# Shorter reciprocal-square-root chain on negated half-means, reordered closing sums of the seven-product block, and deferral of the last transposed bank in the final norm

A Trainium2 kernel in Tile, reviewed for correctness before it was run.

## The reference

~~~python
import math
import jax, jax.numpy as jnp
from jax import lax
import numpy as np
D_MODEL = 2048
BATCH = 1
SEQ = 256
DEPTH = 2
MEM_LEN = 256
A_WIDTH = D_MODEL // 2
B_WIDTH = D_MODEL - A_WIDTH
DIFF_HEAD_DIM = 64
DIFF_HEADS = B_WIDTH // (2 * DIFF_HEAD_DIM)
CONF_KERNEL = 31
SHORT_KERNEL = 3
C_WIDTH = D_MODEL
X_HEADS = 4
X_HEAD_DIM = D_MODEL // X_HEADS
D_FF = 4 * D_MODEL
Q_BLOCK = 128
EPS = 1e-6
N_EVEN = (DEPTH + 1) // 2
N_ODD = DEPTH // 2
EVEN_IN = 2 * A_WIDTH + 3 * B_WIDTH
ODD_IN = 3 * C_WIDTH
kernel_name = "hybrid_conformer_diffattn_shortconv_trunk"
def rms_norm(x, g):
    x32 = x.astype(jnp.float32)
    y = x32 * lax.rsqrt(jnp.mean(jnp.square(x32), axis=-1, keepdims=True) + EPS)
    return (y * g.astype(jnp.float32)).astype(x.dtype)
def layer_norm(x, g, b):
    x32 = x.astype(jnp.float32)
    mu = jnp.mean(x32, axis=-1, keepdims=True)
    var = jnp.mean(jnp.square(x32 - mu), axis=-1, keepdims=True)
    y = (x32 - mu) * lax.rsqrt(var + EPS)
    return (y * g.astype(jnp.float32) + b.astype(jnp.float32)).astype(x.dtype)
def causal_dwconv(x, w):
    k_len, ch = w.shape
    return lax.conv_general_dilated(
        x, w[:, None, :].astype(x.dtype), window_strides=(1,), padding=[(k_len - 1, 0)],
        dimension_numbers=("NWC", "WIO", "NWC"), feature_group_count=ch)
def diff_attention(q, k, v, lam):
    bn, s_len, h, _, d = q.shape
    nb = s_len // Q_BLOCK
    qb = q.reshape(bn, nb, Q_BLOCK, h, 2, d).transpose(1, 0, 2, 3, 4, 5)
    k_pos = jnp.arange(s_len)
    scale = d ** -0.5
    def block(args):
        q_blk, i = args
        s = jnp.einsum('bqhcd,bkhcd->bhcqk', q_blk, k).astype(jnp.float32) * scale
        q_pos = i * Q_BLOCK + jnp.arange(Q_BLOCK)
        mask = k_pos[None, :] <= q_pos[:, None]
        s = jnp.where(mask, s, -jnp.inf)
        p = jax.nn.softmax(s, axis=-1)
        a = p[:, :, 0] - lam * p[:, :, 1]
        return jnp.einsum('bhqk,bkhe->bqhe', a.astype(v.dtype), v)
    o = lax.map(block, (qb, jnp.arange(nb)))
    return o.transpose(1, 0, 2, 3, 4).reshape(bn, s_len, h, 2 * d)
def even_mixer(h, w_in, conv_w, conv_b, ln_g, ln_b, lq1, lk1, lq2, lk2, subln_g, w_out, lambda_init):
    bn, s_len, _ = h.shape
    z = h @ w_in
    a_val, a_gate, q, k, v = jnp.split(
        z, [A_WIDTH, 2 * A_WIDTH, 2 * A_WIDTH + B_WIDTH, 2 * A_WIDTH + 2 * B_WIDTH], axis=-1)
    a = a_val * jax.nn.sigmoid(a_gate)
    a = causal_dwconv(a, conv_w) + conv_b
    a = jax.nn.silu(layer_norm(a, ln_g, ln_b))
    q = q.reshape(bn, s_len, DIFF_HEADS, 2, DIFF_HEAD_DIM)
    k = k.reshape(bn, s_len, DIFF_HEADS, 2, DIFF_HEAD_DIM)
    v = v.reshape(bn, s_len, DIFF_HEADS, 2 * DIFF_HEAD_DIM)
    f32 = jnp.float32
    lam = (jnp.exp(jnp.sum(lq1.astype(f32) * lk1.astype(f32)))
           - jnp.exp(jnp.sum(lq2.astype(f32) * lk2.astype(f32))) + lambda_init)
    o = diff_attention(q, k, v, lam)
    o = rms_norm(o, subln_g) * (1.0 - lambda_init)
    o = o.reshape(bn, s_len, B_WIDTH)
    return jnp.concatenate([a, o], axis=-1) @ w_out
def odd_mixer(h, w_in, conv_w, w_out):
    z = h @ w_in
    b_gate, c_gate, u = jnp.split(z, 3, axis=-1)
    y = b_gate * causal_dwconv(c_gate * u, conv_w)
    return y @ w_out
def cross_attention(h, mem_n, wq, wk, wv, wo):
    bn, s_len, _ = h.shape
    m_len = mem_n.shape[1]
    q = (h @ wq).reshape(bn, s_len, X_HEADS, X_HEAD_DIM)
    k = (mem_n @ wk).reshape(bn, m_len, X_HEADS, X_HEAD_DIM)
    v = (mem_n @ wv).reshape(bn, m_len, X_HEADS, X_HEAD_DIM)
    s = jnp.einsum('bshd,bmhd->bhsm', q, k).astype(jnp.float32) * (X_HEAD_DIM ** -0.5)
    p = jax.nn.softmax(s, axis=-1)
    o = jnp.einsum('bhsm,bmhd->bshd', p.astype(v.dtype), v).reshape(bn, s_len, D_MODEL)
    return o @ wo
def sq_relu_mlp(h, w1, w2):
    return jnp.square(jax.nn.relu(h @ w1)) @ w2
def setup_inputs(seed: int = 0) -> dict:
    key = jax.random.key(seed)
    ks = iter(jax.random.split(key, 32))
    f32 = jnp.float32
    def dense(shape):
        return jax.random.normal(next(ks), shape, f32) * (shape[-2] ** -0.5)
    def gain(shape):
        return 1.0 + 0.02 * jax.random.normal(next(ks), shape, f32)
    def small(shape, scale=0.02):
        return scale * jax.random.normal(next(ks), shape, f32)
    return {
        "x": jax.random.normal(next(ks), (BATCH, SEQ, D_MODEL), f32),
        "mem": jax.random.normal(next(ks), (BATCH, MEM_LEN, D_MODEL), f32),
        "mem_norm_g": gain((D_MODEL,)),
        "final_norm_g": gain((D_MODEL,)),
        "mix_norm_g": gain((DEPTH, D_MODEL)),
        "xattn_norm_g": gain((DEPTH, D_MODEL)),
        "mlp_norm_g": gain((DEPTH, D_MODEL)),
        "even_w_in": dense((N_EVEN, D_MODEL, EVEN_IN)),
        "conv_a_w": jax.random.normal(next(ks), (N_EVEN, CONF_KERNEL, A_WIDTH), f32) * (CONF_KERNEL ** -0.5),
        "conv_a_b": small((N_EVEN, A_WIDTH)),
        "ln_a_g": gain((N_EVEN, A_WIDTH)),
        "ln_a_b": small((N_EVEN, A_WIDTH)),
        "lambda_q1": small((N_EVEN, DIFF_HEAD_DIM), 0.1),
        "lambda_k1": small((N_EVEN, DIFF_HEAD_DIM), 0.1),
        "lambda_q2": small((N_EVEN, DIFF_HEAD_DIM), 0.1),
        "lambda_k2": small((N_EVEN, DIFF_HEAD_DIM), 0.1),
        "subln_g": gain((N_EVEN, 2 * DIFF_HEAD_DIM)),
        "even_w_out": dense((N_EVEN, D_MODEL, D_MODEL)),
        "odd_w_in": dense((N_ODD, D_MODEL, ODD_IN)),
        "conv_c_w": jax.random.normal(next(ks), (N_ODD, SHORT_KERNEL, C_WIDTH), f32) * (SHORT_KERNEL ** -0.5),
        "odd_w_out": dense((N_ODD, C_WIDTH, D_MODEL)),
        "xq_w": dense((DEPTH, D_MODEL, D_MODEL)),
        "xk_w": dense((DEPTH, D_MODEL, D_MODEL)),
        "xv_w": dense((DEPTH, D_MODEL, D_MODEL)),
        "xo_w": dense((DEPTH, D_MODEL, D_MODEL)),
        "mlp_w1": dense((DEPTH, D_MODEL, D_FF)),
        "mlp_w2": dense((DEPTH, D_FF, D_MODEL)),
    }
def reference(x, mem, mem_norm_g, final_norm_g, mix_norm_g, xattn_norm_g, mlp_norm_g,
              even_w_in, conv_a_w, conv_a_b, ln_a_g, ln_a_b, lambda_q1, lambda_k1,
              lambda_q2, lambda_k2, subln_g, even_w_out, odd_w_in, conv_c_w, odd_w_out,
              xq_w, xk_w, xv_w, xo_w, mlp_w1, mlp_w2):
    mem_n = rms_norm(mem, mem_norm_g)
    for l in range(DEPTH):
        hn = rms_norm(x, mix_norm_g[l])
        if l % 2 == 0:
            e = l // 2
            lambda_init = 0.8 - 0.6 * math.exp(-0.3 * l)
            x = x + even_mixer(hn, even_w_in[e], conv_a_w[e], conv_a_b[e], ln_a_g[e], ln_a_b[e],
                               lambda_q1[e], lambda_k1[e], lambda_q2[e], lambda_k2[e],
                               subln_g[e], even_w_out[e], lambda_init)
        else:
            o = l // 2
            x = x + odd_mixer(hn, odd_w_in[o], conv_c_w[o], odd_w_out[o])
        x = x + cross_attention(rms_norm(x, xattn_norm_g[l]), mem_n,
                                xq_w[l], xk_w[l], xv_w[l], xo_w[l])
        x = x + sq_relu_mlp(rms_norm(x, mlp_norm_g[l]), mlp_w1[l], mlp_w2[l])
    return rms_norm(x, final_norm_g)
_drawn_inputs = setup_inputs
def setup_inputs(seed=0):
    import zlib
    import numpy as np
    out = dict(_drawn_inputs(seed))
    spreads = {}
    factors = {'mem_norm_g': 8.0,
     'final_norm_g': 8.64,
     'xattn_norm_g': 8.0,
     'ln_a_g': 5.048,
     'ln_a_b': 5.844,
     'lambda_q2': 8.0,
     'subln_g': 4.264,
     'mlp_norm_g': 3.345}
    for name, (base, spread) in spreads.items():
        noise = np.random.default_rng([zlib.crc32(name.encode()), seed]).standard_normal(out[name].shape)
        drawn = base * np.exp(spread * noise) if base else spread * noise
        out[name] = __import__('jax').numpy.asarray(drawn.astype(out[name].dtype))
    for name, factor in factors.items():
        out[name] = (out[name] * factor).astype(out[name].dtype)
    return out
~~~

## The kernel before

This version passed the check below.

Parts that the change does not touch are left out, as marked.

~~~python
from contextlib import ExitStack
import numpy as np
import concourse.bass as bass
import concourse.tile as tile
from concourse import mybir
from concourse.masks import make_identity
from concourse._compat import with_exitstack
F32 = mybir.dt.float32
F32R = mybir.dt.float32r
I32 = mybir.dt.int32
AF = mybir.ActivationFunctionType
ALU = mybir.AluOpType
AX = mybir.AxisListType
P = 128
D = 2048
S = 256
NC = D // P
AW = 1024
NA = AW // P
H1 = 8
XH = 4
EPS = 1e-6
LAM0 = 0.2
NEG = -3.0e38
CK = 31
VEC = {}
# ... lines 27 to 34 left out
NV = _n
NG = VEC["conv_a_b"]
@with_exitstack
def trunk(ctx: ExitStack, tc: tile.TileContext, d):
    nc = tc.nc
    T, G = nc.tensor, nc.gpsimd
    inorder = [False]
    class Engine:
        def __init__(self, engine, token):
            self.engine, self.token = engine, token
        def __getattr__(self, name):
# ... lines 46 to 51 left out
    V, A = Engine(nc.vector, "dve"), Engine(nc.scalar, "act")
    head = ctx.enter_context(tc.tile_pool(name="head", bufs=1))
    xpool = ctx.enter_context(tc.tile_pool(name="xpool", bufs=1))
    half = ctx.enter_context(tc.tile_pool(name="half", bufs=13))
    wraw = ctx.enter_context(tc.tile_pool(name="wraw", bufs=4))
    wspl = ctx.enter_context(tc.tile_pool(name="wspl", bufs=3))
    tmp = ctx.enter_context(tc.tile_pool(name="tmp", bufs=2))
    const = ctx.enter_context(tc.tile_pool(name="const", bufs=1))
    small = ctx.enter_context(tc.tile_pool(name="small", bufs=4))
    gvec = head.tile([P, NG], F32, name="gvec")
    mrbc = head.tile([P, S], F32, name="mrbc")
    head.tile([P, 480 - NG - S], F32, name="rest")
    brow = small.tile([P, 2], F32, name="brow", bufs=1)
    small.tile([P, 88], F32, name="even", bufs=1)
    pools = {}
    BUFS = {"att": {"t32": 7, "rb": 3, "sq": 2}, "mlp": {"t32": 2, "rb": 1}}
    def scratch(tag, name, shape=(P, S)):
        return pools[pools["now"]].tile(list(shape), F32, tag=tag, name=name, bufs=BUFS[pools["now"]][tag])
    ps_mm = ctx.enter_context(tc.tile_pool(name="ps_mm", bufs=4, space=bass.MemoryType.PSUM))
    ps_at = ctx.enter_context(tc.tile_pool(name="ps_at", bufs=3, space=bass.MemoryType.PSUM))
    ps_nm = ctx.enter_context(tc.tile_pool(name="ps_nm", bufs=1, space=bass.MemoryType.PSUM))
    def f(ap):
        return ap.bitcast(F32)
    x = xpool.tile([P, NC, S], F32, name="x")
    nc.sync.dma_start(out=gvec, in_=d["vec"][:, :NG])
    vec = const.tile([P, NV - NG], F32, name="vec")
    ident = const.tile([P, P], F32, name="ident")
    make_identity(nc, ident)
    onec = {}
    for n in (2048, 1024, 128):
        onec[n] = const.tile([P, 1], F32, name=f"onec{n}")
        G.memset(onec[n], 1.0 / n)
    idle = half.tile([P, 512], F32R, tag="half", name="idle")
    V.memset(f(idle), 0.0)
    rest = ps_nm.tile([P, 512], F32, tag="nm", name="rest")
    for _ in range(11):
        T.matmul(rest, idle[:, :P], idle, start=True, stop=True)
    zero = small.tile([P, 1], F32, name="zero", bufs=1)
# ... lines 90 to 94 left out
    neglam = const.tile([P, 1], F32, name="neglam")
    subg = const.tile([P, 1], F32, name="subg")
    def load_vec():
# ... lines 98 to 101 left out
        ls = small.tile([P, 2], F32, name="ls", bufs=1)
        V.reduce_sum(out=ls, in_=lp, axis=AX.X)
        le = small.tile([P, 2], F32, name="le", bufs=1)
# ... lines 105 to 108 left out
    GRP = 2
# ... lines 110 to 112 left out
    END = 1 << 30
    background, stages = [], []
    rate, calls, strict = [0], [0], [False]
    def ordered(i, token):
        tc.stamp_issue_order_token(i.ins, token)
    def later(fn, lag=4):
        background.append((calls[0] + lag, fn))
    def stage(delay, fn):
        stages.append((calls[0] + delay, fn))
    def run_later(n, upto):
        while n and background and background[0][0] <= upto:
            background.pop(0)[1]()
            n -= 1
    def run_stages(upto):
        while True:
            due = [e for e in stages if e[0] <= upto]
            if not due:
                return
            stages.remove(due[0])
# ... lines 132 to 140 left out
    def weights(src):
# ... lines 142 to 144 left out
        raw = wraw.tile([P, 1024], F32, tag="raw", name="raw")
        hi = wspl.tile([P, 1024], F32R, tag="whi", name="whi")
        lo = wspl.tile([P, 1024], F32R, tag="wlo", name="wlo", bufs=4)
# ... lines 148 to 162 left out
    def proj_group(srcs, act, order=(0, 1)):
        pp = [ps_mm.tile([P, 512], F32, tag="mm", name="mm") for _ in srcs]
# ... lines 165 to 180 left out
    def proj_long(src, act):
        ps = ps_mm.tile([P, 512], F32, tag="mm", name="mm")
# ... lines 183 to 191 left out
    def proj_rows(src, xh, xl, before=None):
        pp = [ps_mm.tile([P, 512], F32, tag="mm", name="mmr") for _ in range(2)]
        for g in range(8):
# ... lines 195 to 197 left out
            for j in range(2):
                k = g * 2 + j
                w = slice(j * 512, (j + 1) * 512)
                rows = [slice(t * P, (t + 1) * P) for t in range(2)]
                for n, (xx, ww) in enumerate(((xh, hi), (xl, hi), (xh, lo))):
                    for t in range(2):
                        mm(pp[t], xx(k)[:, rows[t]], ww[:, w], start=k == 0 and n == 0, stop=k == NC - 1 and n == 2)
        return pp
    class Act:
        def __init__(self, nch, name):
            self.t = [half.tile([P, 4, 2, S], F32R, tag="half", name=name) for _ in range(nch // 4)]
# ... lines 209 to 228 left out
    def mean_rows(acc, n, pool=None, tag="nm"):
        ps = (pool or ps_nm).tile([P, 512], F32, tag=tag, name="nmr")
        for t in range(2):
            mm(ps[:, t:t + 1], acc[:, t * P:(t + 1) * P], onec[n], start=True, stop=True)
        return ps[:, 0:2]
    def spread(rows):
        ps = ps_nm.tile([P, 512], F32, tag="nm", name="nmb")[:, :S]
        for t in range(2):
            transpose(out=ps[:, t * P:(t + 1) * P], in_=rows[:, t:t + 1].broadcast_to([P, P]), identity=ident)
        return ps
    def rstd_rows(acc, n, pool=None, name="rrow", rows=None, late=None):
        v = small.tile([P, 2], F32, tag="rs_v", name="rs_v")
        V.tensor_scalar(v, mean_rows(acc, n), EPS, None, op0=ALU.add)
        if rows is not None:
            V.scalar_tensor_tensor(v, rows, 1.0 / n, v, op0=ALU.mult, op1=ALU.add)
        if late is not None:
            V.tensor_tensor(v, mean_rows(late, n, ps_mm, "mm"), v, op=ALU.add)
        return rsqrt(v, 2, pool, name)
    def rsqrt(v, w, pool=None, name="rrow"):
        y = (pool or small).tile([P, w], F32, tag=f"{name}{w}", name=name, bufs=4 if w == 2 and not pool else 1)
        V.tensor_scalar(y.bitcast(I32), v.bitcast(I32), -0.5, float(0x5F3759DF), op0=ALU.mult, op1=ALU.add)
        V.tensor_scalar(v, v, -0.5, None, op0=ALU.mult)
        t = small.tile([P, w], F32, tag=f"rs_t{w}", name="rs_t", bufs=2 if w == 2 else 1)
        for _ in range(3):
            V.tensor_tensor(t, y, y, op=ALU.mult)
            V.tensor_tensor(t, t, v, op=ALU.mult)
            V.scalar_tensor_tensor(y, t, 1.5, y, op0=ALU.add, op1=ALU.mult)
        return y
    def to_sbuf(ps, pool=None, name="rb"):
        r = pool.tile([P, S], F32, tag=name, name=name) if pool else scratch("rb", name)
        A.copy(r, ps)
        return r
    def rstd(acc, n, rows=None):
        return to_sbuf(spread(rstd_rows(acc, n, rows=rows)))
    class SumSq:
        def __init__(self):
            self.acc = tmp.tile([P, S], F32, tag="accsq", name="accsq")
            self.first, self.rows = True, None
        def add(self, src):
            if self.first:
                A.activation(self.acc, src, AF.Square)
                self.first = False
                return
            sq = scratch("sq" if pools["now"] == "att" else "t32", "sq")
            A.activation(sq, src, AF.Square)
            V.tensor_tensor(self.acc, self.acc, sq, op=ALU.add)
    def tmp32(name="t32"):
        return scratch("t32", name)
    def residual(k, ps, nxt, ss, gname):
        for i in range(2):
            V.tensor_tensor(x[:, k], x[:, k], ps[:, i * S:(i + 1) * S], op=ALU.add)
        if nxt is not None:
            nxt.put_scaled(k, x[:, k], col(gname, k))
        if ss is not None:
            ss.add(x[:, k])
        if gname == "final_norm_g" and ss is not None:
            A.activation(x[:, k], x[:, k], AF.Copy, scale=col(gname, k))
    def softmax_rows(src, width, scale):
        mx = small.tile([P, 1], F32, tag="mx", name="mx")
        V.reduce_max(out=mx, in_=src, axis=AX.X)
        nm = small.tile([P, 1], F32, tag="nmx", name="nmx")
        V.tensor_scalar(nm, mx, -scale, None, op0=ALU.mult)
        return softmax_from(src, nm, width, scale)
    def softmax_from(src, bias, width, scale):
        p = pools["att"].tile([P, S], F32, tag="pexp", name="pexp", bufs=4)
        sm = small.tile([P, 1], F32, tag="psum", name="psum")
        A.activation(p[:, :width], src, AF.Exp, bias=bias, scale=scale, accum_out=sm)
        inv = small.tile([P, 1], F32, tag="pinv", name="pinv")
# ... lines 297 to 299 left out
    def even_mixer():
        xa, ss = Act(NC, "xn"), SumSq()
        w = d["even_in"]
        mask = pools["att"].tile([P, 2, P], F32, name="mask", bufs=1)
# ... lines 304 to 306 left out
        def load_x(g):
            nc.sync.dma_start(out=x[:, 2 * g:2 * g + 2], in_=d["xT"][:, 2 * g:2 * g + 2])
            for k in (2 * g, 2 * g + 1):
                xa.put_scaled(k, x[:, k], col("mix0", k))
                stage(4, lambda k=k: ss.add(x[:, k]))
            if g == 7:
                stage(6, x_rows)
        rr = {}
        def x_rows():
            rr["col"] = rstd_rows(ss.acc, D, const, "rcol")
            stage(2, x_spread)
        def x_spread():
            rr["bc"] = to_sbuf(spread(rr["col"]))
        vh = half.tile([P, 2, AW], F32R, tag="half", name="vh")
        vl = half.tile([P, 2, AW], F32R, tag="half", name="vl")
# ... lines 322 to 325 left out
        rc, r = rr["col"], rr["bc"]
        for n, pp in enumerate(pps):
            for t in range(2):
                o = slice(n * 512, (n + 1) * 512)
# ... lines 330 to 332 left out
        orig = half.tile([P, H1, S], F32, tag="half", name="orig")
# ... lines 334 to 340 left out
        ov = small.tile([P, 2 * H1], F32, tag="ov", name="ov", bufs=1)
        def scores(h, q, k):
            pr = {}
            banks = [ps_at.tile([P, 512], F32, tag="at", name="sc") for _ in range(2)]
            for t in range(2):
                tq = slice(t * P, (t + 1) * P)
                for c in range(2):
                    e = slice(c * 64, (c + 1) * 64)
                    ks = slice(0, (t + 1) * P)
                    ps = banks[c][:, t * S:t * S + (t + 1) * P]
                    mm(ps, q[e, 0, tq], k[e, 0, ks], start=True, stop=False)
                    mm(ps, q[e, 1, tq], k[e, 0, ks], start=False, stop=False)
                    mm(ps, q[e, 0, tq], k[e, 1, ks], start=False, stop=True)
            for t in range(2):
                wd = (t + 1) * P
                for c in range(2):
                    sc = tmp32("scm")
                    mn = small.tile([P, 1], F32, tag="mx", name="mn")
                    V.tensor_tensor_reduce(
                        out=sc[:, :wd], in0=banks[c][:, t * S:t * S + wd],
                        in1=mask.rearrange("p a b -> p (a b)")[:, S - wd:],
                        scale=1.0, scalar=-NEG, op0=ALU.add, op1=ALU.min, accum_out=mn)
                    pr[t, c] = softmax_from(sc[:, :wd], mn, wd, -1.0)
            for t in range(2):
# ... lines 365 to 368 left out
                V.scalar_tensor_tensor(p0[:, :wd], p0[:, :wd], i0, p1[:, :wd], op0=ALU.mult, op1=ALU.add)
            stage(D1, lambda: turn(h, pr))
        def turn(h, pr):
            pt = ps_at.tile([P, 512], F32, tag="at", name="ptd")
# ... lines 373 to 376 left out
            ahl = pools["att"].tile([P, 2, 512], F32R, tag="pt", name="ahl")
            G.memset(f(ahl[:, :, S:S + P]), 0.0)
            for o, n in ((0, S), (S + P, P)):
                A.copy(ahl[:, 0, o:o + n], pt[:, o:o + n])
                V.tensor_tensor(ahl[:, 1, o:o + n], pt[:, o:o + n], f(ahl[:, 0, o:o + n]), op=ALU.subtract)
            stage(D2, lambda: heads_out(h, ahl))
        def heads_out(h, ahl):
            po = ps_at.tile([P, 512], F32, tag="at", name="po")[:, :S]
            hs = slice(h * P, (h + 1) * P)
            for kt in range(2):
# ... lines 387 to 389 left out
                mm(po, vh[:, kt, hs], ahl[:, 1, o], start=False, stop=kt == 1)
            osq = scratch("sq", "osq")
            A.activation(osq, po, AF.Square)
            A.activation(orig[:, h], po, AF.Copy, scale=subg)
            stage(D3, lambda: head_mean(h, osq))
        def head_mean(h, osq):
            V.tensor_scalar(ov[:, 2 * h:2 * h + 2], mean_rows(osq, P), EPS, None, op0=ALU.add)
            if h == H1 - 1:
                stage(1, heads_norm)
        def heads_norm():
            orow = rsqrt(ov, 2 * H1)
            rr["co"] = Act(H1, "co")
            for h in range(H1):
                stage(3 + 2 * h, lambda h=h: head_norm(h, orow))
        def head_norm(h, orow):
            on = tmp32("on")
            V.tensor_tensor(on, orig[:, h], to_sbuf(spread(orow[:, 2 * h:2 * h + 2])), op=ALU.mult)
            rr["co"].put(h, on)
        def mem_rows():
            mem_r["col"] = rstd_rows(mss.acc, D, const, "mrcol")
            stage(3, mem_spread)
        def mem_spread():
            A.copy(mrbc, spread(mem_r["col"]))
        mem_r["bc"] = mrbc
        def head(h):
# ... lines 415 to 417 left out
            qkt = pools["att"].tile([P, 2, 2, S], F32R, tag="pt", name="dqk")
            q, k = qk(h, qkt[:, 0], "dq", -0.125), qk(H1 + h, qkt[:, 1], "dk", 1.0)
            stage(D0, lambda h=h, q=q, k=k: scores(h, q, k))
        a = half.tile([P, NA, S], F32, tag="half", name="a")
        cv = half.tile([P, NA, S], F32, tag="half", name="cv")
        lsum = pools["att"].tile([P, S], F32, tag="lsum", name="lsum", bufs=1)
        def gated(c):
# ... lines 425 to 431 left out
            def tap(c=c, i=i, j=CK - 1):
                s = CK - 1 - j
                if not s:
                    ordered(V.tensor_scalar(cv[:, c], a[:, c], col("conv_a_w", i + j), col("conv_a_b", c),
                                            op0=ALU.mult, op1=ALU.add), "lo")
# ... lines 437 to 444 left out
            for j in range(CK - 1, -1, -1):
                later(lambda tap=tap, j=j: tap(j=j))
            later(total)
        for n in range(0, NA, GRP):
# ... lines 449 to 456 left out
        def ln_mean():
            rows = small.tile([P, 2], F32, tag="mu", name="mu", bufs=1)
            V.tensor_copy(rows, mean_rows(lsum, AW))
            stage(1, lambda: ln_spread(rows))
        def ln_spread(rows):
            ln["mu"] = to_sbuf(spread(rows))
            ln["ss"] = SumSq()
            for c in range(NA):
                later(lambda c=c: ln_center(c), 1)
            later(ln_rows, 1)
        def ln_center(c):
            V.tensor_tensor(cv[:, c], cv[:, c], ln["mu"], op=ALU.subtract)
            ln["ss"].add(cv[:, c])
        def ln_rows():
            stage(1, ln_rstd)
        def ln_rstd():
            rows = rstd_rows(ln["ss"].acc, AW)
            stage(3, lambda: ln_rspread(rows))
        def ln_rspread(rows):
            ln["r"] = to_sbuf(spread(rows))
            ln["cat"] = Act(NA, "ca")
            for c in range(NA):
                later(lambda c=c: ln_out(c), 1)
        def ln_out(c):
            y = tmp32("lny")
# ... lines 482 to 492 left out
        cat_a, cat_o = ln["cat"], rr["co"]
        nxt, nss = Act(NC, "xn"), SumSq()
        cat = joined(cat_a, cat_o)
        for c, ps in enumerate(proj_group([d["even_out"][c] for c in range(3)], cat, (1, 0))):
            residual(c, ps, nxt, nss, "xat0")
        for c in range(3, NC):
            residual(c, proj_long(d["even_out"][c], cat), nxt, nss, "xat0")
        return nxt, nss, kmem
    def odd_mixer(xa, ss):
        w = d["odd_in"]
        y, m = Act(NC, "y"), Act(NC, "mem")
        begun = [NC, 2 * NC, 0, NC + 1]
        made = dict(zip(begun, proj_group([w[c] for c in begun], xa, (1, 0))))
        r = rstd(ss.acc, D, ss.rows)
        for c in range(NC):
            if c % 2:
# ... lines 509 to 529 left out
    def mem_piece(m, ss, g):
        raw = wraw.tile([P, 1024], F32, tag="raw", name="memraw")
# ... lines 532 to 538 left out
    def cross_keys(l, m):
        keys = [half.tile([P, 2, 4, S], F32, tag="half", name="keys") for _ in range(2)]
# ... lines 541 to 543 left out
        vals = [half.tile([P, 2, 2, 512], F32, tag="half", name="vals") for _ in range(2)]
# ... lines 545 to 548 left out
    def split(src, shape):
        hl = half.tile([P, 2] + shape, F32R, tag="half", name="hl")
# ... lines 551 to 553 left out
    def cross(l, xa, ss, kmem):
# ... lines 555 to 558 left out
        def scores(h, q, k):
            v = split(vals[h // 2][:, h % 2], [2, 512])
            pr = []
            for t in range(2):
                tq = slice(t * P, (t + 1) * P)
                ps = ps_at.tile([P, 512], F32, tag="at", name="sx")[:, :S]
# ... lines 565 to 572 left out
        def turn(h, pr, v):
            pt = ps_at.tile([P, 512], F32, tag="at", name="ptx")
# ... lines 575 to 578 left out
            pb = pools["att"].tile([P, 2, 512], F32R, tag="pt", name="pb")
# ... lines 580 to 582 left out
        def heads_out(h, pb, v):
            if h % 2 == 0:
                oa.t += Act(8, "o").t
            for i in range(4):
                if i % 2 == 0:
                    bank = ps_at.tile([P, 512], F32, tag="at", name="pox")
                po = bank[:, i % 2 * S:(i % 2 + 1) * S]
                e = slice(i * P, (i + 1) * P)
                for kt in range(2):
# ... lines 592 to 595 left out
                if i % 2:
                    oa.put2(4 * h + i - 1, bank)
        for h in range(XH):
            q = half.tile([P, 2, 4, S], F32R, tag="half", name="xq")
            for i in range(4):
                if i == 3:
                    k = split(keys[h // 2][:, h % 2], [4, S])
                s = summed(proj(d[f"xq{l}"][4 * h + i], xa))
                if r is None:
                    r = rstd(ss.acc, D)
                    strict[0] = True
                V.tensor_tensor(s, s, r, op=ALU.mult)
                A.copy(q[:, 0, i], s)
                V.tensor_tensor(q[:, 1, i], s, f(q[:, 0, i]), op=ALU.subtract)
            stage(X0, lambda h=h, q=q, k=k: scores(h, q, k))
        nxt, nss = Act(NC, "xn"), SumSq()
        for c, ps in enumerate(proj_group([d[f"xo{l}"][c] for c in range(4)], oa)):
            residual(c, ps, nxt, nss, f"mlp{l}")
        strict[0] = False
        for c in range(4, NC):
            residual(c, proj_long(d[f"xo{l}"][c], oa), nxt, nss, f"mlp{l}")
        return nxt, nss
    SEVENS = (0, 1,)
    NS = 8
    class Chunk:
        def __init__(self, src):
            self.src, self.h, self.l = src, [None, None], [None, None]
        def load(self):
            self.raw = [wraw.tile([P, 1024], F32, tag="raw", name="raw") for _ in range(2)]
            for g, raw in enumerate(self.raw):
                ordered(nc.sync.dma_start(out=raw, in_=self.src[:, g * 1024:(g + 1) * 1024]), "load")
        def hi(self, g):
            self.h[g] = wspl.tile([P, 1024], F32R, tag="whi", name="whi")
            A.copy(self.h[g], self.raw[g])
        def lo(self, g):
            self.l[g] = wspl.tile([P, 1024], F32R, tag="wlo", name="wlo", bufs=4)
            V.tensor_tensor(self.l[g], self.raw[g], f(self.h[g]), op=ALU.subtract)
        def lo_added(self, g, pool=None):
            if pool:
                self.l[g] = pool.tile([P, 1024], F32R, tag="half", name="wlo")
            else:
                self.l[g] = wspl.tile([P, 1024], F32R, tag="wlo", name="wlo", bufs=4)
            A.activation(self.l[g], self.raw[g], AF.Copy, scale=-1.0)
            G.dma_start(out=self.l[g], in_=self.raw[g], accum_op=ALU.add)
        def run(self, act, pool, tag):
            self.ps = long_run(pool.tile([P, 512], F32, tag=tag, name="mm"), self.h, self.l, act)
    class Step:
        def __init__(self, src, first):
            self.src, self.first = src, first
        def load(self):
            self.raw = [pools["mlp"].tile([P, 4, 2, P], F32, tag="raws", name="raws", bufs=4) for _ in range(2)]
            for i, t in enumerate(self.raw):
                ordered(nc.sync.dma_start(out=t.rearrange("p c k f -> p c (k f)"),
                                          in_=self.src[4 * i:4 * i + 4].rearrange("c p f -> p c f")), "load")
            self.b1, self.b2 = [t.rearrange("p c k f -> p k c f") for t in self.raw]
        def s_hi(self):
            if self.first:
                s = half.tile([P, 2, 2, 4, P], F32R, tag="half", name="sw")
                self.sh, self.sl = s[:, 0], s[:, 1]
            else:
                self.sh = wspl.tile([P, 2, 4, P], F32R, tag="whi", name="shi")
                self.sl = wspl.tile([P, 2, 4, P], F32R, tag="wlo", name="slo", bufs=4)
# ... lines 658 to 662 left out
        def b_hi(self):
            self.bt = pools["mlp"].tile([P, 2, 4, P], F32R, tag="b22", name="b22", bufs=1)
# ... lines 665 to 673 left out
        def t32_hi(self):
            self.tt = pools["mlp"].tile([P, 2, 2, 4, P], F32R, name="tw", bufs=1)
# ... lines 676 to 678 left out
        def t14_hi(self):
            self.to = half.tile([P, 2, 2, 4, P], F32R, tag="half", name="tw")
# ... lines 681 to 692 left out
                            (4, single[1][1], "t4"), (3, comb[2], "b22"), (6, comb[0], "t2"), (7, comb[1], "t3")):
                h, l = [q.rearrange("p c f -> p (c f)") for q in w[b]]
                mm(pp[i], a[0], h, start=s == 0, stop=False)
                mm(pp[i], a[1], h, start=False, stop=False)
                mm(pp[i], a[0], l, start=False, stop=s == 7)
    class Sevens:
        def __init__(self, acc):
            self.pp = {i: (ps_mm if i < 5 else ps_at).tile([P, 512], F32, tag="mm" if i < 5 else "at", name=f"p{i}")
                       for i in range(1, 8)}
            (c11, c12), (c21, c22) = [[acc[:, i, j * 512:(j + 1) * 512] for j in range(2)] for i in range(2)]
            p, add, sub = self.pp, ALU.add, ALU.subtract
            self.todo = [(c11, 0, add), (c11, p[2], add), (c12, p[5], add), (c12, p[3], add), (c22, p[5], add),
                         (c21, p[4], sub), (0, p[6], add), (c12, 0, add), (0, p[7], add), (c21, 0, add),
                         (c22, 0, add)]
        def start(self):
            self.u = pools["mlp"].tile([P, 1024], F32, tag="u", name="u", bufs=1)[:, :512]
            A.copy(self.u, self.pp[1])
        def sums(self, n):
            for _ in range(min(n, len(self.todo))):
                out, other, op = [self.u if type(q) is int else q for q in self.todo.pop(0)]
                V.tensor_tensor(out, out, other, op=op)
    def turned(rows, nxt=None, g=None):
        chan = x[:, :NS]
        toks = chan.rearrange("p k s -> p (k s)").rearrange("p (t c) -> p t c", t=2)
        banks = [ps_at.tile([P, 512], F32, tag="at", name="xt") for _ in range(3)]
        if g and nxt is None:
            banks.append(ps_mm.tile([P, 512], F32, tag="mm", name="xtm"))
        else:
            banks.append(ps_nm.tile([P, 512], F32, tag="nm", name="xtn"))
        for i, bank in enumerate(banks):
            for j in range(4):
                if rows:
                    src = chan[:, i % 2 * 4 + j, i // 2 * P:(i // 2 + 1) * P]
                else:
                    k = 2 * i + j // 2
                    src = toks[:, j % 2, k * P:(k + 1) * P]
                transpose(out=bank[:, j * P:(j + 1) * P], in_=src, identity=ident)
        for i, bank in enumerate(banks):
            pair = range(2 * i, 2 * i + 2)
            if g and nxt is None:
                for k in pair:
                    A.activation(x[:, k], bank[:, k % 2 * S:(k % 2 + 1) * S], AF.Copy, scale=col(g, k))
                continue
            A.copy(chan[:, 2 * i:2 * i + 2].rearrange("p k s -> p (k s)"), bank)
            for k in pair if nxt else ():
                nxt.put_scaled(k, x[:, k], col(g, k))
        return toks
    def mlp(l, xa, ss, gname):
        w1, w2 = d[f"w1{l}"], d[f"w2{l}"]
        firsts = [[Chunk(w1[qd * NC + c]) for c in range(NC)] for qd in range(4)]
        ns = 4 if l in SEVENS else 3
        seconds = [[Chunk(w2[c][:, qd * D:(qd + 1) * D]) for c in range(NS if qd < ns else 0, NC)] for qd in range(4)]
        steps = [[Step(w2[:NS, :, o:o + 2 * P], o % D == 0) for o in range(qd * D, (qd + 1) * D, 2 * P)]
                 for qd in range(ns)]
        loads = []
        for qd in range(4):
            loads += [[c] for c in firsts[qd]]
            loads += [[s, c] for s, c in zip(steps[qd], seconds[qd])] if qd < ns else [[c] for c in seconds[qd]]
            if qd < ns:
                loads[-8].pop(0)
                loads[-7].pop(0)
        turn = [0]
        row = {}
        nxt = nss = sevens = acc = None
        def fetch(kind):
            if turn[0] + 2 < len(loads):
                for q in loads[turn[0] + 2]:
                    if isinstance(q, kind):
                        q.load()
        def first_out(ps, v, c, between=lambda: None):
            u = tmp32("sum")
            A.copy(u, ps[:, S:])
            between()
            V.tensor_tensor(u, ps[:, :S], u, op=ALU.add)
            V.scalar_tensor_tensor(u, u, 0.0, row["r"], op0=ALU.max, op1=ALU.mult)
            return lambda: A.activation(v[:, c % 4 // 2, c % 2 * 2:c % 2 * 2 + 2].rearrange("p h f -> p (h f)"), u,
                                        AF.Square)
        def hid_hi(hid, v):
            t = half.tile([P, 4, 2, S], F32R, tag="half", name="hid")
# ... lines 772 to 782 left out
        def comb_hi(sa, u):
            t = half.tile([P, 2, 4, 2, P], F32R, tag="half", name="hs")
# ... lines 785 to 797 left out
        for qd in range(4):
            seven, closing = qd < ns, qd == 3
            hid, sa, vs = Act(0, "hid"), [], {}
            chunks, outs = firsts[qd], seconds[qd]
            st = steps[qd] if seven else None
            def units(c):
                if c % 4 == 0:
                    vs[c // 4] = pools["mlp"].tile([P, 2, 4, P], F32, tag="u" if seven and c == 12 else "raws",
                                                   name="uu", bufs=1 if seven and c == 12 else 4)
                return vs[c // 4]
            for c in range(NC):
                chunks[c].run(xa, ps_mm, "mm")
                fetch((Chunk, Step))
                if c in (4, 13) and seven:
                    st[c // 13].load()
                turn[0] += 1
                n = chunks[c + 1] if c + 1 < NC else outs[0]
                finish = []
                if qd == 0 and c < 2:
# ... lines 817 to 819 left out
                    if c == 0:
                        row["s"] = rstd_rows(ss.acc, D)
                    else:
                        row["r"] = to_sbuf(spread(row["s"]))
                    continue
                if qd == 0 and c == 2:
                    first_out(chunks[0].ps, units(0), 0)()
                if c:
                    finish = [first_out(chunks[c - 1].ps, units(c - 1), c - 1, lambda: n.hi(0))]
                else:
                    n.hi(0)
# ... lines 831 to 834 left out
                else:
                    n.hi(1)
                    n.lo(0)
                    n.lo(1)
                for fn in finish:
                    fn()
                g = c // 4 - 1
                if c % 4 == 0 and c:
# ... lines 843 to 852 left out
                if seven:
                    s = st[0]
                    for fn in {6: (s.s_hi, s.s_lo, s.t1), 7: (s.b_hi, s.b_lo, s.t3, s.t2),
                               10: (s.t32_hi, s.t4, s.t32_lo), 11: (s.t14_hi, s.t14_lo)}.get(c, ()):
                        fn()
                if c == NC - 1 and seven:
                    st[1].s_hi()
                    st[1].s_lo()
                if sevens and c < 2:
                    sevens.sums(4 if c == 0 else 11)
                    if c == 1:
                        sevens = None
                if c == 3 and (qd == 0 or not seven):
                    acc = turned(qd == 0)
            if seven:
                first_out(chunks[15].ps, units(15), 15)()
                sevens = Sevens(acc)
                hid_hi(hid, vs[3])
                hid_lo(hid, vs[3])
                if closing:
                    nxt, nss = Act(NC, "xn") if l == 0 else None, SumSq()
                for k in range(8):
                    st[k].run(sevens.pp, hid, sa, k)
                    fetch(Step)
                    w = outs[k]
                    w.hi(1)
                    if closing and k == 7:
                        sevens.start()
                    if k and closing:
                        residual(NS + k - 1, outs[k - 1].ps, nxt, nss if l else None, gname)
                        if w.l[0] is None:
                            w.lo(0)
                    elif k:
                        second_out(NS + k - 1, outs[k - 1].ps)
                        w.lo(0)
                    w.run(hid, ps_nm, "nm")
                    fetch(Chunk)
                    turn[0] += 1
                    if k < 7:
                        s = st[k + 1]
                        if k:
                            s.s_hi()
                            s.s_lo()
                        outs[k + 1].lo_added(1)
                        s.b_hi()
                        s.t1()
# ... lines 899 to 908 left out
                        if k == 4:
                            comb_hi(sa, vs[3])
                            comb_lo(sa, vs[3])
                        outs[k + 1].hi(0)
                        if closing and l and k == 6:
                            outs[k + 1].lo_added(0, half)
                    elif closing:
                        sevens.sums(11)
                        nss.rows = brow
                        for t in range(2):
                            A.activation(pools["mlp"].tile([P, 1024], F32, tag="raws", name="junk", bufs=4), acc[:, t],
                                         AF.Square, accum_out=nss.rows[:, t:t + 1])
                        late = SumSq() if l else None
                        nss.late = late and late.acc
                        residual(NC - 1, w.ps, nxt, late, gname)
                        turned(False, nxt, gname)
                        if l == 0:
                            pairs = [x[:, k:k + 2].rearrange("p a s -> p (a s)") for k in range(NS, NC, 2)]
                            sq = [pools["mlp"].tile([P, 1024], F32, tag="raws", name="sq2", bufs=4)[:, :512]
                                  for _ in range(2)]
                            for i, q in enumerate(pairs):
                                A.activation(sq[min(i, 1)], q, AF.Square)
                                if i:
                                    V.tensor_tensor(sq[0], sq[0], sq[1], op=ALU.add)
                            V.tensor_tensor(nss.acc, sq[0][:, :S], sq[0][:, S:], op=ALU.add)
                        strict[0] = inorder[0] = False
                    else:
                        n = firsts[qd + 1][0]
                        n.hi(0)
                        n.lo(0)
                        sevens.start()
                        n.hi(1)
                        sevens.sums(2)
                        n.lo(1)
                        sevens.sums(4)
                continue
            nxt, nss = Act(NC, "xn") if l == 0 else None, SumSq()
            for c in range(NC):
                if c == 0:
                    first_out(chunks[15].ps, units(15), 15)()
                    hid_hi(hid, vs[3])
                    hid_lo(hid, vs[3])
                outs[c].run(hid, ps_mm, "mm")
                fetch(Chunk)
                turn[0] += 1
                if c + 1 < NC:
                    outs[c + 1].hi(0)
                if c:
                    residual(c - 1, outs[c - 1].ps, nxt, nss, gname)
                if c + 1 < NC:
                    outs[c + 1].lo(0)
                    outs[c + 1].hi(1)
                    outs[c + 1].lo(1)
            strict[0] = inorder[0] = False
            residual(NC - 1, outs[-1].ps, nxt, nss, gname)
        return nxt, nss
    def scoped(name, fn, *a):
        pools["now"] = name
        with tc.tile_pool(name=name, bufs=4) as pools[name]:
            return fn(*a)
    def attentions(first):
        a = even_mixer() if first else odd_mixer(*state)
        return cross(0 if first else 1, *a)
    def last(*a):
        _, ss = mlp(1, *a)
        r = spread(rstd_rows(ss.acc, D, rows=ss.rows, late=ss.late))
        for n, k in enumerate((8, 9, 10, 12, 14, 0, 2, 4, 6)):
            w = 1 if n < 2 else 2
            o = slice(k, k + w)
            V.tensor_tensor(x[:, o], x[:, o], r.rearrange("p (a s) -> p a s", a=1).broadcast_to([P, w, S]), op=ALU.mult)
            (nc.scalar if n % 2 else nc.sync).dma_start(out=d["yT"][:, o], in_=x[:, o])
    state = scoped("att", attentions, True)
# ... lines 981 to 992 left out
def kernel(**inputs):
# ... lines 994 to 1022 left out
    d = {k: nc.dram_tensor(k, a.shape, F32, kind="ExternalInput").ap() for k, a in arrays.items()}
    d["yT"] = nc.dram_tensor("yT", (P, NC, S), F32, kind="ExternalOutput").ap()
# ... lines 1025 to 1030 left out
~~~

## The change

The change shortens the serial tail of each RMS norm. The mean matmul now delivers minus half the mean, so the separate scaling of `v` goes away, and one third-order step plus one Newton step replace three Newton steps. In the closing quarter of the MLP, four of the block sums that need only finished products are issued earlier, between a residual add and its follow-up work. In the last layer the fourth bank of the turn back to channel layout is held until the row statistics are issued, so that the reciprocal square root starts sooner.

~~~diff
--- before.py
+++ after.py
@@ -61,9 +61,9 @@
     gvec = head.tile([P, NG], F32, name="gvec")
     mrbc = head.tile([P, S], F32, name="mrbc")
     head.tile([P, 480 - NG - S], F32, name="rest")
     brow = small.tile([P, 2], F32, name="brow", bufs=1)
-    small.tile([P, 88], F32, name="even", bufs=1)
+    small.tile([P, 64], F32, name="even", bufs=1)
     pools = {}
     BUFS = {"att": {"t32": 7, "rb": 3, "sq": 2}, "mlp": {"t32": 2, "rb": 1}}
     def scratch(tag, name, shape=(P, S)):
         return pools[pools["now"]].tile(list(shape), F32, tag=tag, name=name, bufs=BUFS[pools["now"]][tag])
@@ -77,11 +77,11 @@
     vec = const.tile([P, NV - NG], F32, name="vec")
     ident = const.tile([P, P], F32, name="ident")
     make_identity(nc, ident)
     onec = {}
-    for n in (2048, 1024, 128):
-        onec[n] = const.tile([P, 1], F32, name=f"onec{n}")
-        G.memset(onec[n], 1.0 / n)
+    for n in (-2048, -1024, -128, 1024):
+        onec[n] = const.tile([P, 1], F32, name=f"onec{abs(n)}{"p" if n > 0 else ""}")
+        G.memset(onec[n], 1.0 / n if n > 0 else 0.5 / n)
     idle = half.tile([P, 512], F32R, tag="half", name="idle")
     V.memset(f(idle), 0.0)
     rest = ps_nm.tile([P, 512], F32, tag="nm", name="rest")
     for _ in range(11):
@@ -237,23 +237,26 @@
             transpose(out=ps[:, t * P:(t + 1) * P], in_=rows[:, t:t + 1].broadcast_to([P, P]), identity=ident)
         return ps
     def rstd_rows(acc, n, pool=None, name="rrow", rows=None, late=None):
         v = small.tile([P, 2], F32, tag="rs_v", name="rs_v")
-        V.tensor_scalar(v, mean_rows(acc, n), EPS, None, op0=ALU.add)
+        V.tensor_scalar(v, mean_rows(acc, -n), -0.5 * EPS, None, op0=ALU.add)
         if rows is not None:
-            V.scalar_tensor_tensor(v, rows, 1.0 / n, v, op0=ALU.mult, op1=ALU.add)
+            V.scalar_tensor_tensor(v, rows, -0.5 / n, v, op0=ALU.mult, op1=ALU.add)
         if late is not None:
-            V.tensor_tensor(v, mean_rows(late, n, ps_mm, "mm"), v, op=ALU.add)
+            V.tensor_tensor(v, mean_rows(late, -n, ps_mm, "mm"), v, op=ALU.add)
         return rsqrt(v, 2, pool, name)
     def rsqrt(v, w, pool=None, name="rrow"):
         y = (pool or small).tile([P, w], F32, tag=f"{name}{w}", name=name, bufs=4 if w == 2 and not pool else 1)
-        V.tensor_scalar(y.bitcast(I32), v.bitcast(I32), -0.5, float(0x5F3759DF), op0=ALU.mult, op1=ALU.add)
-        V.tensor_scalar(v, v, -0.5, None, op0=ALU.mult)
-        t = small.tile([P, w], F32, tag=f"rs_t{w}", name="rs_t", bufs=2 if w == 2 else 1)
-        for _ in range(3):
-            V.tensor_tensor(t, y, y, op=ALU.mult)
-            V.tensor_tensor(t, t, v, op=ALU.mult)
-            V.scalar_tensor_tensor(y, t, 1.5, y, op0=ALU.add, op1=ALU.mult)
+        V.tensor_scalar(y.bitcast(I32), v.bitcast(I32), -0.5, float(0x5F3759DF - 0x40400000), op0=ALU.mult, op1=ALU.add)
+        t, a = [small.tile([P, w], F32, tag=f"{n}{w}", name=n, bufs=1) for n in ("rs_t", "rs_a")]
+        V.tensor_tensor(t, y, y, op=ALU.mult)
+        V.tensor_tensor(t, t, v, op=ALU.mult)
+        V.tensor_scalar(a, t, 1.5, 2.5, op0=ALU.mult, op1=ALU.add)
+        V.tensor_tensor(t, a, t, op=ALU.mult)
+        V.scalar_tensor_tensor(y, t, 1.875, y, op0=ALU.add, op1=ALU.mult)
+        V.tensor_tensor(t, y, y, op=ALU.mult)
+        V.tensor_tensor(t, t, v, op=ALU.mult)
+        V.scalar_tensor_tensor(y, t, 1.5, y, op0=ALU.add, op1=ALU.mult)
         return y
     def to_sbuf(ps, pool=None, name="rb"):
         r = pool.tile([P, S], F32, tag=name, name=name) if pool else scratch("rb", name)
         A.copy(r, ps)
@@ -273,11 +276,12 @@
             A.activation(sq, src, AF.Square)
             V.tensor_tensor(self.acc, self.acc, sq, op=ALU.add)
     def tmp32(name="t32"):
         return scratch("t32", name)
-    def residual(k, ps, nxt, ss, gname):
+    def residual(k, ps, nxt, ss, gname, between=lambda: None):
         for i in range(2):
             V.tensor_tensor(x[:, k], x[:, k], ps[:, i * S:(i + 1) * S], op=ALU.add)
+        between()
         if nxt is not None:
             nxt.put_scaled(k, x[:, k], col(gname, k))
         if ss is not None:
             ss.add(x[:, k])
@@ -392,9 +396,9 @@
             A.activation(osq, po, AF.Square)
             A.activation(orig[:, h], po, AF.Copy, scale=subg)
             stage(D3, lambda: head_mean(h, osq))
         def head_mean(h, osq):
-            V.tensor_scalar(ov[:, 2 * h:2 * h + 2], mean_rows(osq, P), EPS, None, op0=ALU.add)
+            V.tensor_scalar(ov[:, 2 * h:2 * h + 2], mean_rows(osq, -P), -0.5 * EPS, None, op0=ALU.add)
             if h == H1 - 1:
                 stage(1, heads_norm)
         def heads_norm():
             orow = rsqrt(ov, 2 * H1)
@@ -695,48 +699,56 @@
                 mm(pp[i], a[0], h, start=s == 0, stop=False)
                 mm(pp[i], a[1], h, start=False, stop=False)
                 mm(pp[i], a[0], l, start=False, stop=s == 7)
     class Sevens:
-        def __init__(self, acc):
+        def __init__(self, acc, closing):
             self.pp = {i: (ps_mm if i < 5 else ps_at).tile([P, 512], F32, tag="mm" if i < 5 else "at", name=f"p{i}")
                        for i in range(1, 8)}
             (c11, c12), (c21, c22) = [[acc[:, i, j * 512:(j + 1) * 512] for j in range(2)] for i in range(2)]
             p, add, sub = self.pp, ALU.add, ALU.subtract
             self.todo = [(c11, 0, add), (c11, p[2], add), (c12, p[5], add), (c12, p[3], add), (c22, p[5], add),
                          (c21, p[4], sub), (0, p[6], add), (c12, 0, add), (0, p[7], add), (c21, 0, add),
                          (c22, 0, add)]
+            if closing:
+                self.todo = [self.todo[n] for n in (1, 2, 4, 5, 3, 0, 6, 7, 8, 9, 10)]
         def start(self):
             self.u = pools["mlp"].tile([P, 1024], F32, tag="u", name="u", bufs=1)[:, :512]
             A.copy(self.u, self.pp[1])
         def sums(self, n):
             for _ in range(min(n, len(self.todo))):
                 out, other, op = [self.u if type(q) is int else q for q in self.todo.pop(0)]
                 V.tensor_tensor(out, out, other, op=op)
-    def turned(rows, nxt=None, g=None):
+    def turned(rows, nxt=None, g=None, held=None):
         chan = x[:, :NS]
         toks = chan.rearrange("p k s -> p (k s)").rearrange("p (t c) -> p t c", t=2)
         banks = [ps_at.tile([P, 512], F32, tag="at", name="xt") for _ in range(3)]
         if g and nxt is None:
             banks.append(ps_mm.tile([P, 512], F32, tag="mm", name="xtm"))
         else:
             banks.append(ps_nm.tile([P, 512], F32, tag="nm", name="xtn"))
-        for i, bank in enumerate(banks):
+        def turn(i, bank):
             for j in range(4):
                 if rows:
                     src = chan[:, i % 2 * 4 + j, i // 2 * P:(i // 2 + 1) * P]
                 else:
                     k = 2 * i + j // 2
                     src = toks[:, j % 2, k * P:(k + 1) * P]
                 transpose(out=bank[:, j * P:(j + 1) * P], in_=src, identity=ident)
-        for i, bank in enumerate(banks):
+        def out(i, bank):
             pair = range(2 * i, 2 * i + 2)
             if g and nxt is None:
                 for k in pair:
                     A.activation(x[:, k], bank[:, k % 2 * S:(k % 2 + 1) * S], AF.Copy, scale=col(g, k))
-                continue
+                return
             A.copy(chan[:, 2 * i:2 * i + 2].rearrange("p k s -> p (k s)"), bank)
             for k in pair if nxt else ():
                 nxt.put_scaled(k, x[:, k], col(g, k))
+        n = 4 if held is None else 3
+        for fn in (turn, out):
+            for i in range(n):
+                fn(i, banks[i])
+        if held is not None:
+            held += [lambda: turn(3, banks[3]), lambda: out(3, banks[3])]
         return toks
     def mlp(l, xa, ss, gname):
         w1, w2 = d[f"w1{l}"], d[f"w2{l}"]
         firsts = [[Chunk(w1[qd * NC + c]) for c in range(NC)] for qd in range(4)]
@@ -865,9 +877,9 @@
                 if c == 3 and (qd == 0 or not seven):
                     acc = turned(qd == 0)
             if seven:
                 first_out(chunks[15].ps, units(15), 15)()
-                sevens = Sevens(acc)
+                sevens = Sevens(acc, closing)
                 hid_hi(hid, vs[3])
                 hid_lo(hid, vs[3])
                 if closing:
                     nxt, nss = Act(NC, "xn") if l == 0 else None, SumSq()
@@ -878,9 +890,10 @@
                     w.hi(1)
                     if closing and k == 7:
                         sevens.start()
                     if k and closing:
-                        residual(NS + k - 1, outs[k - 1].ps, nxt, nss if l else None, gname)
+                        residual(NS + k - 1, outs[k - 1].ps, nxt, nss if l else None, gname,
+                                 lambda: sevens.sums(4 if k == 7 else 0))
                         if w.l[0] is None:
                             w.lo(0)
                     elif k:
                         second_out(NS + k - 1, outs[k - 1].ps)
@@ -920,9 +933,10 @@
                                          AF.Square, accum_out=nss.rows[:, t:t + 1])
                         late = SumSq() if l else None
                         nss.late = late and late.acc
                         residual(NC - 1, w.ps, nxt, late, gname)
-                        turned(False, nxt, gname)
+                        nss.held = [] if l else None
+                        turned(False, nxt, gname, nss.held)
                         if l == 0:
                             pairs = [x[:, k:k + 2].rearrange("p a s -> p (a s)") for k in range(NS, NC, 2)]
                             sq = [pools["mlp"].tile([P, 1024], F32, tag="raws", name="sq2", bufs=4)[:, :512]
                                   for _ in range(2)]
@@ -970,9 +984,12 @@
         a = even_mixer() if first else odd_mixer(*state)
         return cross(0 if first else 1, *a)
     def last(*a):
         _, ss = mlp(1, *a)
-        r = spread(rstd_rows(ss.acc, D, rows=ss.rows, late=ss.late))
+        rows = rstd_rows(ss.acc, D, rows=ss.rows, late=ss.late)
+        for fn in ss.held:
+            fn()
+        r = spread(rows)
         for n, k in enumerate((8, 9, 10, 12, 14, 0, 2, 4, 6)):
             w = 1 if n < 2 else 2
             o = slice(k, k + w)
             V.tensor_tensor(x[:, o], x[:, o], r.rearrange("p (a s) -> p a s", a=1).broadcast_to([P, w, S]), op=ALU.mult)
~~~

## The check

The check is the build for the chip, then a run in the instruction-level simulator with its race detector on. The run must end, and the outputs must be finite and agree with the reference within bounds. The ways it can end:

A. it passes
B. a data race: two accesses to the same memory (SBUF, PSUM or DRAM) that nothing orders, a PSUM bank conflict among them
C. a semaphore race: a wait that different increments can meet, or an increment or clear that is not ordered with a wait and can change what the wait sees
D. deadlock or hang: instructions wait on each other for ever, whether the build finds the cycle, the simulator stops, or the run times out
E. NaN or inf turns up in an output or on the way
F. wrong values: finite, but they differ from the reference by more than the check allows
G. a read of memory that was never written or still holds another tile's data, or an access out of bounds
H. the build refuses the kernel: no space, an operand or instruction that the hardware rules do not allow, or a check of the builder such as low-precision accumulation
I. the chip stops the program with an error

## The review, before the run

**Reciprocal square root.** `onec[-n]` holds `0.5 / n` with n negative, so `v` = -0.5(mean + EPS). The `rows` and `late` terms carry the same factor.
- Seed: as int32, the bits of `v` are -2^31 + bits(V) - 2^23. Times -0.5 this gives 0x40400000 - bits(V)/2. Adding `0x5F3759DF - 0x40400000` restores the old seed.
- First step: with t = -Vy²/2, `(1.5t + 2.5)t + 1.875` equals 1.875 - 1.25e + 0.375e², where e = Vy². That is the right third-order polynomial. An error of 0.034 falls to about 1e-4, and the Newton step takes it to about 1.5e-8. Safe.
- Callers: `heads_norm` receives `ov` in the new form. `ln_mean` still uses the positive `onec[1024]`.

**Space.** If tiles pad to 32 bytes, `const` gains one tile (32 bytes). `small` gains `rs_a2` and `rs_a16` (96 bytes) and loses one `rs_t2` buffer (32 bytes). Shrinking `even` from 88 to 64 columns returns 96 bytes, so the total is unchanged. With `bufs=1`, `rs_t` and `rs_a` are touched only by consecutive Vector operations, so no slot cycle forms.

**Closing sums.** The order (1,2,4,5,3,0,6,...) keeps entry 0 ahead of entry 6, which changes `u`. The first four need p2, p5, p5 and p4, all finished by `st[7].run`, which is issued earlier. They write `x[:, :8]`, while the residual touches chunk 14. `sums(11)` then takes the remaining seven. Safe.

**PSUM.** `banks[3]` is now first written after the `late` mean tile of the same tag. Four `mm` slots exist, and p1 to p4 are released by the sums. No deadlock is seen.

**Held bank: the place that deserves least trust.** `turned` works in place. `toks` is a view of the same bytes as `chan = x[:, :NS]`, with flat index t*1024 + c and 256 columns per chunk. For `rows=False` the source is `toks[:, j % 2, k * P:(k + 1) * P]` with `k = 2 * i + j // 2`. The reads and writes are:

| bank | `turn` reads | `out` writes |
|---|---|---|
| 0 | x[:,0], x[:,4] | x[:,0], x[:,1] |
| 1 | x[:,1], x[:,5] | x[:,2], x[:,3] |
| 2 | x[:,2], x[:,6] | x[:,4], x[:,5] |
| 3 | x[:,3], x[:,7] | x[:,6], x[:,7] |

The old code ran all four turns before any `out`, so every source was in PSUM before it was overwritten. In layer 1 `nss.held = []`, so `n` is 3. The loop runs turns 0 to 2 and then outs 0 to 2. `out(1)` executes `A.activation(x[:, k], ..., scale=col(g, k))` for k = 2 and 3.

Only later does `last` call the held `turn(3, banks[3])`. It reads flat columns 768 to 1023, which is `x[:, 3]`. By then this chunk holds channel-major, gain-scaled data, not token rows. `x[:, 7]` is still intact.

Dependency tracking does not help. It follows program order, so it makes the transpose wait for `out(1)` and read the new bytes in a fully ordered way. No race or unwritten read is reported.

`banks[3]` therefore gets a transpose of the wrong data for j = 0 and 2, the first 128 tokens of chunks 6 and 7. `out(3)` writes it to `x[:, 6]` and `x[:, 7]`, and these go to `yT`. That is 256 channels by 128 tokens, one sixteenth of the output, finite and unrelated to the reference. The row statistics come from `ss.acc`, `brow` and `ss.late`, all taken before the turn, so the rest stays right. Layer 0 passes `held=None` and keeps the safe order.

**Other.** The nested double quotes in `f"onec{abs(n)}{"p" if n > 0 else ""}"` need Python 3.12, which leaves a small build risk. Omitted lines could also index `onec` by an old key, which is unlikely.

Chances: A 3%, B 1%, C 0.5%, D 1%, E 0.5%, F 90%, G 1%, H 2.5%, I 0.5%.

Forecast: F

## The result

The version gave wrong values.

~~~text
output 0 (1, 256, 2048): relative error 2.190e+00 (under 2e-2 is asked for); farthest at (0, 23, 949): -331.9769592285156 for -0.6735793352127075
~~~

## The repair

A later version passed the same check. Against the failing version:

~~~diff
--- before.py
+++ after.py
@@ -736,24 +736,24 @@
         def out(i, bank):
             pair = range(2 * i, 2 * i + 2)
             if g and nxt is None:
                 for k in pair:
                     A.activation(x[:, k], bank[:, k % 2 * S:(k % 2 + 1) * S], AF.Copy, scale=col(g, k))
                 return
             A.copy(chan[:, 2 * i:2 * i + 2].rearrange("p k s -> p (k s)"), bank)
             for k in pair if nxt else ():
                 nxt.put_scaled(k, x[:, k], col(g, k))
-        n = 4 if held is None else 3
-        for fn in (turn, out):
-            for i in range(n):
-                fn(i, banks[i])
+        todo = [lambda i=i, fn=fn: fn(i, banks[i]) for fn in (turn, out) for i in range(4)]
         if held is not None:
-            held += [lambda: turn(3, banks[3]), lambda: out(3, banks[3])]
+            held += todo[2:]
+            todo = todo[:2]
+        for fn in todo:
+            fn()
         return toks
     def mlp(l, xa, ss, gname):
         w1, w2 = d[f"w1{l}"], d[f"w2{l}"]
         firsts = [[Chunk(w1[qd * NC + c]) for c in range(NC)] for qd in range(4)]
         ns = 4 if l in SEVENS else 3
         seconds = [[Chunk(w2[c][:, qd * D:(qd + 1) * D]) for c in range(NS if qd < ns else 0, NC)] for qd in range(4)]
         steps = [[Step(w2[:NS, :, o:o + 2 * P], o % D == 0) for o in range(qd * D, (qd + 1) * D, 2 * P)]
                  for qd in range(ns)]
         loads = []
~~~

## Why

**The fault.** `turned` rewrites the first eight chunks of `x` in place. `toks` is only another view of `chan = x[:, :NS]`, so the transposes read the same bytes that the write-backs overwrite. Each transpose must therefore come before any write-back that overwrites its sources; doing every transpose before any write-back is one order that meets this. The version before the change kept this order with two separate loops.

The failing version breaks it for the last layer, where `nss.held = []`:

- `n = 4 if held is None else 3` makes the loop run turns 0 to 2 and then outs 0 to 2.
- `held += [lambda: turn(3, banks[3]), lambda: out(3, banks[3])]` leaves turn 3 for `last`, after those three write-backs.

**What bank 3 reads.** Its sources are `toks[:, j % 2, k * P:(k + 1) * P]` with k = 6, 6, 7, 7.
- For j = 0 and 2 this is flat columns 768 to 1023, which is `x[:, 3]`.
- For j = 1 and 3 it is `x[:, 7]`, which is still intact.

`out(1)` has by then stored channel-major data in `x[:, 2]` and `x[:, 3]`, already multiplied by `col(g, k)`. Half of bank 3 is thus a transpose of the wrong data. `out(3)` writes it to tokens 0 to 127 of chunks 6 and 7 and applies the gain a second time.

**How the message follows.** Channel 949 is 7 * 128 + 53, so it lies in chunk 7, and token 23 lies in the first half. That point is inside the damaged block. For j = 2 the value there comes from the chunk-3 channel on partition 23, at token 128 + 53 = 181.

The size fits too. The damaged block is 256 * 128 of 2048 * 256 elements, one sixteenth. Its values carry the final gain twice, and `final_norm_g` is scaled by 8.64, so they are about 8.64 times too large and unrelated to the reference. If the error is a ratio of norms, it should be near sqrt((8.64² + 1) / 16) = 2.17. The tool printed 2.190e+00.

No ordering check objects, because the late transpose is ordered after the write-back in program order. It reads initialised bytes that hold the wrong contents.

**The repair.** This line restores the order:

`todo = [lambda i=i, fn=fn: fn(i, banks[i]) for fn in (turn, out) for i in range(4)]`

The list is turns 0 to 3 followed by outs 0 to 3. With `held`, `todo[:2]` runs turns 0 and 1 at once, and `held += todo[2:]` defers turns 2 and 3 and all four outs. `last` runs the held list from front to back, so no write-back precedes any transpose. This cures the fault, since every source is in PSUM before its bytes are overwritten. The defaults `i=i, fn=fn` are needed so that each deferred call keeps its own arguments.

The diff against the failing version touches nothing else. The new `rsqrt` polynomial, the negated `onec` columns, the reordered `self.todo`, the `between` hook and the smaller `even` tile all stay in the version that passed. They did not cause the failure.

**Not settled.** The host code that maps `yT` to the output is left out, so channel = 128 * chunk + partition is inferred, though the reported point agrees with it. The definition of the relative error is not shown. Why the repair splits after two turns is not shown either. Running all four turns at once and deferring only outs would also keep the order (not run).

## On a chip

It would do the same harm on a chip: one sixteenth of the final output would be wrong, with no error raised. This rests on the code, where the late transpose is properly ordered after the write-back and simply reads overwritten data.

## The review in hindsight

The review named the cause and the letter. The deciding step was the table of what each bank's `turn` reads against what each `out` writes. It showed that `out(1)` overwrites `x[:, 3]` before the held `turn(3, banks[3])` reads it. The predicted area, the first 128 tokens of chunks 6 and 7, contains the reported point (0, 23, 949).

It stopped short of the magnitude. It called the stale data "gain-scaled" but did not add that `out(3)` scales it again. If the error is a ratio of norms, that second gain explains why it is above 2 rather than near 0.35, the figure for unrelated data of normal size in one sixteenth of the output.

One side remark is inexact: "p1 to p4 are released by the sums". The product p1 is read only by `A.copy(self.u, self.pp[1])` in `start`. This did not affect the forecast.

## What to carry to other kernels

When part of an in-place permutation or transpose is deferred, list the bytes each piece reads and the bytes each piece writes, through every view of the buffer. Each read must stay ahead of every write that overwrites its bytes. Check this for the order in which the pieces are issued after the deferral, and check what the code between the pieces does to the same buffer. Dependency tracking by program order gives no protection here: the version built and ran to its end with a race detector on, and only the comparison with the reference showed the fault.
